# A change to a kernel

A Trainium2 kernel in raw Bass. Each change is traced through the code before it is run; then its result is given, and at the end why.

## The inputs

From the reference program:

~~~python
D_MODEL = 1024
BATCH = 1
SEQ = 512
DEPTH = 1
CHUNK = 64
EPS = 1e-6
MLA_HEADS = 8
MLA_Q_RANK = 384
MLA_KV_RANK = 256
MLA_NOPE = 64
MLA_ROPE = 32
MLA_V = 64
MLA_QK = MLA_NOPE + MLA_ROPE
ROPE_THETA = 10000.0
Q_BLOCK = 128
RWKV_HEADS = 8
RWKV_HEAD = 64
RWKV_DIM = RWKV_HEADS * RWKV_HEAD
W_LORA = 64
A_LORA = 64
G_LORA = 128
LN_X_EPS = 64e-5
MIX_WIDTH = MLA_HEADS * MLA_V + RWKV_DIM
MLA_COLS = MLA_Q_RANK + MLA_KV_RANK + MLA_ROPE
RWKV_COLS = 3 * RWKV_DIM + W_LORA + A_LORA + G_LORA
IN_COLS = MLA_COLS + RWKV_COLS
MLA_SPLITS = (MLA_Q_RANK, MLA_Q_RANK + MLA_KV_RANK)
RWKV_SPLITS = (RWKV_DIM, 2 * RWKV_DIM, 3 * RWKV_DIM, 3 * RWKV_DIM + W_LORA, 3 * RWKV_DIM + W_LORA + A_LORA)
PEER_HEADS = 8
N_KEYS = 128
N_EXPERTS = N_KEYS * N_KEYS
PEER_DQ = 256
PEER_DHALF = PEER_DQ // 2
PEER_TOPK = 16
TOK_BLOCK = 128
CONV_CH = D_MODEL // 2
CONV_K = 31
CONV_GROUPS = 8
POOL_CH = D_MODEL // 2
POOL_WINDOWS = (2, 4, 8, 16)
N_POOL_GROUPS = len(POOL_WINDOWS)
FFN_K = 3
def setup_inputs(seed=0):
    out = dict(first_inputs(seed))
    for name, value in second_inputs(seed + 1).items():
        if name != "x":
            out[name + "_2"] = value
    return out
def setup_inputs(seed=0):
    import zlib
    import numpy as np
    out = dict(_drawn_inputs(seed))
    spreads = {}
    factors = {'g_cq': 2.83,
     'g_qnorm': 2.874,
     'g_knorm': 3.053,
     'g_attn_out': 9.706,
     'w2': 2.963,
     'a0': 2.846,
     'ln_x_w': 14.013,
     'ln_x_b': 13.756,
     'g_ffn': 8.037,
     'b_ada_2': 8.0,
     'b_dw_a_2': 8.0,
     'ln_a_g_2': 200.0,
     'ln_a_b_2': 200.0,
     'pool_scale_2': 164.107,
     'ln1_b_2': 2.854,
     'b_dw_f_2': 27.502,
     'ln2_b_2': 2.831}
    for name, (base, spread) in spreads.items():
        noise = np.random.default_rng([zlib.crc32(name.encode()), seed]).standard_normal(out[name].shape)
        drawn = base * np.exp(spread * noise) if base else spread * noise
        out[name] = __import__('jax').numpy.asarray(drawn.astype(out[name].dtype))
    for name, factor in factors.items():
        out[name] = (out[name] * factor).astype(out[name].dtype)
    return out
~~~

## The kernel

This version passes the check below. Parts that the changes do not touch are left out, as marked.

~~~python
from contextlib import ExitStack
import numpy as np
import concourse.bass as bass
from concourse import mybir
ALU = mybir.AluOpType
ACT = mybir.ActivationFunctionType
F32 = mybir.dt.float32
I32 = mybir.dt.int32
U32 = mybir.dt.uint32
AX = mybir.AxisListType.X
P = 128
S = 512
NT = S // P
D = 1024
KD = D // P
EPS = 1e-6
LN_EPS = 1e-5
H = 8
DQK = 96
DN = 64
DR = 32
HALF = DR // 2
QR = 384
KVR = 256
MLA_COLS = QR + KVR + DR
RD = 512
RM = RD // P
LN_X_EPS = 64e-5
KAPPA = float(np.exp(-0.5))
LEVELS = 7
NK = 128
TOPK = 16
NSEL = H * TOPK
RING = 8
CONV_K = 31
POOL = (2, 4, 8, 16)
D_FF = 2816
NF = D_FF // P
ALPHA = 2.0 ** 0.25
ADA_EARLY = 4
ADD_AT, NORM_AT, TURN_AT, EXP_AT = 2, (6, 10, 14), 24, 112
STEPS = 32
SELECT_AT = [15 + 3 * i for i in range(STEPS)]
GATES_AT = 120
CH = 4096
NWR = 3
JOBS = [
    ("hT", 4, 4), ("pm", 4, 4), ("cT", 3, 2), ("q", 4, 4), ("kv", 4, 4), ("qkT", 12, 8),
    ("att", 40, 64), ("pr", 2, 0), ("lora", 12, 0), ("kn", 0, 4), ("bonus", 0, 1),
    ("tok", 4, 8),
    ("inv0", 28, 48), ("inv1", 28, 48), ("chain", 12, 28),
    ("yT", 8, 4), ("wo", 4, 12), ("pq", 8, 8), ("s", 16, 0), ("ada", 8, 0),
    ("modc", 0, 1), ("acc", 8, 8), ("in2", 24, 4), ("ln", 0, 2), ("pw", 0, 8),
    ("yb", 0, 8), ("wout", 4, 12), ("up", 44, 0), ("down", 4, 4), ("end", 0, 0),
]
FIRST_A, FIRST_D = {}, {}
_a = _d = 0
for _name, _na, _nd in JOBS:
    FIRST_A[_name], FIRST_D[_name] = _a, _d
    _a, _d = _a + _na, _d + _nd
PR_EARLY, PR_IN_ATT = 4, 12
def pr_after(u):
    m = PR_EARLY + (u - 2) // 3
    return m if (u - 2) % 3 == 0 and PR_EARLY <= m < PR_IN_ATT else None
def unit_job(u):
    return FIRST_A["att"] + u + sum(pr_after(v) is not None for v in range(u))
def pr_job(m):
    if m < PR_EARLY:
        return FIRST_A["qkT"] + m
    return FIRST_A["att"] + 4 * (m - PR_EARLY) + 3 if m < PR_IN_ATT else FIRST_A["pr"] + m - PR_IN_ATT
def _cols(items):
    at, n = {}, 0
    for name, w in items:
        at[name] = (n, n + w)
        n += w
    return at, n
CONST, NCONST = _cols([("ident", P), ("ones", P), ("zero", P), ("lowrow", P), ("negrow", P),
                       ("level", LEVELS * P), ("strict", P), ("incl", P), ("heads", P), ("head2", 2),
                       ("invfreq", HALF), ("iota", TOPK), ("cnt", 4 * 16)])
VECS = [("g_mix", 8), ("mu", 14), ("g_cq", 3), ("g_ckv", 2), ("w0", 4), ("a0", 4), ("k_k", 4), ("k_a", 4),
        ("r_k", 4), ("c", 8), ("b_mod", 32), ("w_conv", 4 * CONV_K), ("b_conv", 4), ("ln_a_g", 4),
        ("ln_a_b", 4), ("pool_scale", 8), ("w_ff", 44 * 3), ("b_ff", 44)]
VEC, NVEC = _cols(VECS)
ROW1, NROW1 = _cols([("g_q", DQK), ("g_k", DQK), ("g_attn", RD), ("ln_x_w", RD), ("ln_x_b", RD)])
ROW2, NROW2 = _cols([("b_g1", D), ("b_g2", D), ("ln1_g", D), ("ln1_b", D), ("ln2_g", D), ("ln2_b", D)])
def constants():
    c = np.zeros((P, NCONST), np.float32)
    def put(name, v):
        a, b = CONST[name]
        c[:, a:b] = v
    i, j = np.arange(P)[:, None], np.arange(P)[None, :]
    put("ident", i == j)
    put("ones", 1.0)
    lev = [((j & (1 << l)) > 0) & ((i & (1 << l)) == 0) & ((i >> (l + 1)) == (j >> (l + 1)))
           for l in range(LEVELS)]
    put("level", np.concatenate(lev, 1))
    put("strict", i < j)
    put("incl", i <= j)
    put("heads", (i // 64) == (j // 64))
# ... lines 100 to 107 left out
def build(nc, x, pos, cst, vec, row1, gffn, row2, w_in, w_uq, w_uk, w_uv, lora, w_o, w_pq, keys, uv,
          w_ada, w_in2, w_pw, w_pool, w_out, w_up, w_down, out):
    with ExitStack() as ctx:
        def sb(name, shape, dt=F32):
            return ctx.enter_context(nc.sbuf_tensor(name, shape, dt))
        X = sb("X", [P, NT, D])
        HN = sb("HN", [P, NT, D])
        HT = sb("HT", [P, KD, S])
        WR = sb("WR", [P, NWR, CH])
        AR = sb("AR", [P, 22784])
        C = sb("C", [P, NCONST])
        V = sb("V", [P, NVEC])
        RW = sb("RW", [P, 2048])
        SC = sb("SC", [P, 1240])
        PA = ctx.enter_context(nc.psum_tensor("PA", [P, 4, 512], F32))
        PD = ctx.enter_context(nc.psum_tensor("PD", [P, 4, 512], F32))
        def cc(name):
            return C[:, CONST[name][0]:CONST[name][1]]
        def vv(name, m=None):
            a, b = VEC[name]
            return V[:, a:b] if m is None else V[:, a + m:a + m + 1]
        def r1(name):
            return RW[:, ROW1[name][0]:ROW1[name][1]]
        def ar(a, n, *dims):
            v = AR[:, a:a + n]
            if len(dims) == 1:
                return v.rearrange("p (a b) -> p a b", a=dims[0])
            if len(dims) == 2:
                return v.rearrange("p (a b c) -> p a b c", a=dims[0], b=dims[1])
            return v
        ident = cc("ident")
        LV = cc("level").rearrange("p (l n) -> p l n", l=LEVELS)
        names = ["a_full", "a_free", "d_full", "d_free", "dve", "act",
                 "in_x", "in_const", "in_gffn", "in_row2", "out_done",
                 "xn", "xn2", "xn3", "xn4",
                 "cn", "qk_normed", "smax", "probs", "raw_used", "lora_in", "prt",
                 "kx_sq", "rkk", "rexp", "rhat",
                 "ct", "x1t", "tmid", "ycomb",
                 "topk", "idx", "dots", "geluv", "gates", "gelu", "gated", "diag", "uv_used", "csil",
                 "bufs", "conv", "convsq", "silu_in", "silu", "pooled", "merged",
                 "lnx", "upraw_used", "gelu_in", "ff", "fin", "row2free",
                 "peer_clear", "sscan", "Lm", "ffgelu", "var", "rstd"]
        s = {}
        for nm in names:
            s[nm] = ctx.enter_context(nc.semaphore(nm))
        w_sem = [ctx.enter_context(nc.semaphore(f"w_slot{i}")) for i in range(NWR)]
        uv_full = [ctx.enter_context(nc.semaphore(f"uv_full{i}")) for i in range(RING)]
        n = {nm: 0 for nm in names}
        def tell(ins, name):
            n[name] += 1
            ins.then_inc(s[name], 1)
        QK = ar(0, 6144).rearrange("p (t g d) -> p t g d", t=NT, g=2 * H)
        QKT = ar(6144, 8192, 2 * H)
        VA = ar(14336, 2048, NT)
        CT = ar(16384, 2560, 5)
        PM = ar(18944, 2688, NT)
        PB = ar(18944, 1024, 2)
        PT = ar(19968, 1024, 2)
        RT, KT, VT, LT = (ar(2048 * i, 2048, 4) for i in range(4))
        SG, CS, AT, KK, GT, E1, E2 = (ar(2048 * i, 2048, 4) for i in range(4, 11))
        RAW = ar(16384, 4 * 513, 4)
        VTOK = HT[:, 0:4, :]
        KTOK, BTOK = SG, CS
        MT, CTL, XI, ZI = VT, LT, E1, E2
        def XT(h):
            return HT[:, 4 + h, :] if h < 4 else WR[:, 0, 512 * (h - 4):512 * (h - 4) + 512]
        MATS = [ar(4096, 3072).rearrange("p (m h n) -> p m h n", m=3, h=H),
                ar(18432, 3072).rearrange("p (m h n) -> p m h n", m=3, h=H)]
        FS = [ar(4096 + 3072, 1024, 2), ar(18432 + 3072, 1024, 2)]
        UV = AR[:, 0:RING * 2048].rearrange("p (r n) -> p r n", r=RING)
        QPT = ar(0, 8192, 16)
        SS = [HT[:, 0:4, :].rearrange("p a b -> p (a b)"), HT[:, 4:8, :].rearrange("p a b -> p (a b)"),
              ar(16384, 2048), ar(18432, 2048)]
        CAND = ar(20480, 2048)
        GF = ar(20480, 1024)
        SGA = ar(0, 2048, 4)
        PO = ar(0, 2048, 4)
        YAP = ar(2048, 4 * 542, 4)
        UP = ar(4216, 4 * 528, 4)
        CV = ar(6328, 2048, 4)
        GA = ar(8376, 4096, 8)
        GB = ar(12472, 4096, 8)
        R2 = ar(16600, NROW2)
        MG = HT
        EQ = VT
        SILU = ar(8192, 1024, 8)
        MODROW = ar(9216, 4096)
        FT = ar(0, NF * S, NF)
        HT4 = ar(11264, 4096, 8)
        UR = HN.rearrange("p a b -> p (a b)")[:, 0:4 * 514].rearrange("p (a b) -> p a b", a=4)
        UC = HT[:, 0:4, :]
        sc_at = [0]
        def small(w, dt=F32):
            a = sc_at[0]
            sc_at[0] += w
            assert sc_at[0] <= 1240, sc_at[0]
            v = SC[:, a:a + w]
            return v if dt is F32 else v.bitcast(dt)
# ... lines 206 to 219 left out
        tmid = small(512)
# ... lines 221 to 227 left out
        DG = lvl[:, 0:1024].rearrange("p (r n) -> p r n", r=RING)
        GATE = lvl[:, 1024:1280].rearrange("p (r n) -> p r n", r=2)
        IDX = C[:, CONST["lowrow"][0]:CONST["negrow"][1]].rearrange("p (r n) -> p r n", r=2).bitcast(U32)
        DOT = small(RING)
        GEL = small(RING)
        csil2 = small(8)
        ffst = small(14 * NT)
        chunks = []
        def col_chunk(w, c0, w_cols, chan, job, k=KD):
            chunks.append((k * w_cols, w[:, c0:c0 + w_cols].rearrange("(k p) n -> p k n", p=P), k, chan, job))
        col_chunk(w_in, 0, 512, "a", FIRST_A["pm"] + 3)
# ... lines 239 to 267 left out
        s_down = ctx.enter_context(nc.semaphore("down_chunk"))
        CNUM = {}
        at = 0
# ... lines 271 to 276 left out
        def chunk(pe, number, k=None):
            cols, _, kk, _, _ = chunks[number]
            pe.wait_ge(w_sem[number % NWR], 16 * (number // NWR + 1))
            return WR[:, number % NWR, 0:cols].rearrange("p (k n) -> p k n", k=k or kk)
        block = ctx.enter_context(nc.Block())
        @block.sync
        def _(sp):
# ... lines 284 to 289 left out
            def load(i):
                cols, src, k, _, _ = chunks[i]
                if i >= NWR:
                    _, _, _, chan, job = chunks[i - NWR]
                    if chan == "down":
                        sp.wait_ge(s_down, job + 1)
                    else:
                        sp.wait_ge(s[chan + "_full"], job + 1)
                dst = WR[:, i % NWR, 0:cols]
                if len(src.shape) == 3:
                    dst = dst.rearrange("p (k n) -> p k n", k=k)
                sp.dma_start(dst, src).then_inc(w_sem[i % NWR], 16)
            for i in range(len(chunks)):
                load(i)
                if i == CNUM["pq"]:
                    sp.wait_ge(s["d_free"], FIRST_D["wo"])
                    sp.dma_start(GF, gffn).then_inc(s["in_gffn"], 16)
                if i == CNUM["wout"]:
# ... lines 308 to 314 left out
        def _(pe):
            cnt = {"a": 0, "d": 0}
            def bank(chan):
                j = cnt[chan]
                cnt[chan] += 1
                if j >= 4:
                    pe.wait_ge(s[chan + "_free"], j - 3)
                return (PA if chan == "a" else PD)[:, j % 4, :]
            def full(chan, ins):
                ins.then_inc(s[chan + "_full"], 1)
            def transposes(chan, srcs, rows=P, cols=P):
                b = bank(chan)
                for i, src in enumerate(srcs):
                    ins = nc.tensor.transpose(b[0:cols, rows * i:rows * i + rows], src, ident[0:rows, 0:rows])
                full(chan, ins)
            def product(chan, pairs, w=512, rows=P):
                b = bank(chan)[0:rows, 0:w]
                for i, (lhsT, rhs) in enumerate(pairs):
                    ins = nc.tensor.matmul(b, lhsT, rhs, start=(i == 0), stop=(i == len(pairs) - 1))
                full(chan, ins)
            def turn_block(ready, t, chans):
                pe.wait_ge(s[ready], t + 1)
                for i in range(2):
                    transposes(chans[i], [HN[:, t, P * k:P * k + P] for k in range(4 * i, 4 * i + 4)])
            def turn(ready, count=1):
                for k in range(KD):
                    if k == 0:
                        pe.wait_ge(s[ready], NT * count)
                    transposes("ad"[k % 2], [HN[:, t, P * k:P * k + P] for t in range(NT)])
            pe.wait_ge(s["in_const"], 64)
            turn("xn")
            pe.wait_ge(s["a_free"], FIRST_A["pm"])
            pe.wait_ge(s["d_free"], FIRST_D["pm"])
            w0_, w1_ = chunk(pe, 0), chunk(pe, 1)
            for t in range(NT):
# ... lines 350 to 355 left out
            pe.wait_ge(s["a_free"], FIRST_A["q"])
            pe.wait_ge(s["d_free"], FIRST_D["q"])
            uq = chunk(pe, CNUM["uq"])
            for t in range(NT):
# ... lines 360 to 366 left out
            def projection(m):
                w = chunk(pe, CNUM["pr"] + m // 4)
                product("a", [(w[:, k, P * (m % 4):P * (m % 4) + P], HT[:, k, :]) for k in range(KD)])
# ... lines 370 to 374 left out
            pe.wait_ge(s["a_free"], FIRST_A["att"])
            pe.wait_ge(s["d_free"], FIRST_D["att"])
            units = [(t, h) for t in range(NT) for h in range(H)]
            for u in range(len(units) + 2):
# ... lines 379 to 390 left out
                if u >= 2:
                    t, h = units[u - 2]
                    pe.wait_ge(s["d_free"], FIRST_D["att"] + (1 if u == 2 else 2 * (u - 2)))
                    product("d", [(PT[:, (u - 2) % 2, P * j:P * j + P], VA[:, j, 64 * h:64 * h + 64])
                                  for j in range(t + 1)], 64)
# ... lines 396 to 419 left out
            for t in range(NT):
                transposes("d", [VT[:, m, P * t:P * t + P] for m in range(4)])
            pe.wait_ge(s["rhat"], 4)
            for t in range(NT):
                transposes("a", [KT[:, m, P * t:P * t + P] for m in range(4)])
                transposes("d", [AT[:, m, P * t:P * t + P] for m in range(4)])
            for grp in range(2):
                fa, fd = FIRST_A[f"inv{grp}"], FIRST_D[f"inv{grp}"]
                if grp == 0:
                    pe.wait_ge(s["a_free"], fa)
                    pe.wait_ge(s["d_free"], fd)
                for q in range(4):
                    h = 4 * grp + q
                    o = 64 * (h % 2)
                    b = bank("d")
                    for c in range(NT):
                        sl = slice(P * c, P * c + P)
                        ins = nc.tensor.matmul(b[:, sl], AT[o:o + 64, h // 2, sl], KK[o:o + 64, h // 2, sl],
                                               start=True, stop=True)
                    full("d", ins)
                for q in range(4):
                    pe.wait_ge(s["x1t"], 4 * grp + q + 1)
                    transposes("a", [XT(4 * grp + q)[:, P * c:P * c + P] for c in range(NT)])
                for lev in range(1, LEVELS):
                    last = lev == LEVELS - 1
                    for q in range(4):
                        if lev == 1:
                            pe.wait_ge(s["a_free"], fa + q + 1)
                        else:
                            pe.wait_ge(s["d_free"], fd + 4 + 8 * (lev - 2) + 2 * q + 2)
                        pe.wait_ge(s["ct"], 24 * grp + 4 * (lev - 1) + q + 1)
                        b = bank("a")
                        for c in range(NT):
                            sl = slice(P * c, P * c + P)
                            ins = nc.tensor.matmul(b[:, sl], CTL[:, q, sl], XI[:, q, sl], start=True, stop=True)
                        full("a", ins)
                    for q in range(4):
                        xt = XT(4 * grp + q)
                        pe.wait_ge(s["a_free"], fa + 4 * lev + q + 1)
                        b = bank("d")
                        for c in range(NT):
                            sl = slice(P * c, P * c + P)
                            ins = nc.tensor.matmul(b[:, sl], ZI[:, q, sl], xt[:, sl], start=True, stop=True)
                        full("d", ins)
                        if not last:
                            b = bank("d")
                            for c in range(NT):
                                sl = slice(P * c, P * c + P)
                                ins = nc.tensor.matmul(b[:, sl], xt[:, sl], ZI[:, q, sl], start=True, stop=True)
                            full("d", ins)
            fa, fd = FIRST_A["chain"], FIRST_D["chain"]
            def matrices(c):
                sl = slice(P * c, P * c + P)
                for left, right in ((KT, KK), (KT, RT), (AT, RT)):
                    for odd in range(2):
                        b = bank("d")
                        o = 64 * odd
                        for q in range(4):
                            ins = nc.tensor.matmul(b[:, P * q:P * q + P], left[o:o + 64, q, sl],
                                                   right[o:o + 64, q, sl], start=True, stop=True)
                        full("d", ins)
            matrices(0)
            pe.wait_ge(s["d_free"], fd)
            pe.wait_ge(s["tmid"], 1)
            for c in range(NT):
                sl = slice(P * c, P * c + P)
                mat, f_, sk_ = MATS[c % 2], FS[c % 2][:, 0, :], FS[c % 2][:, 1, :]
                heads = [(h, slice(64 * h, 64 * h + 64)) for h in range(H)]
                pe.wait_ge(s["d_free"], fd + 7 * c + 6)
                b = bank("a")
                for h, hv in heads:
# ... lines 491 to 493 left out
                if c + 1 < NT:
                    matrices(c + 1)
                pe.wait_ge(s["a_free"], fa + 3 * c + 1)
                b = bank("a")
                for h, hv in heads:
                    ins = nc.tensor.matmul(b[:, hv], XT(h)[:, sl], f_[:, hv], start=True, stop=True)
                full("a", ins)
                pe.wait_ge(s["a_free"], fa + 3 * c + 2)
                b = bank("d")
                for pr in range(4):
# ... lines 504 to 514 left out
            def modulation(w):
                product("a", [(SILU[:, k, :], w[:, k, :]) for k in range(KD)])
            pe.wait_ge(s["csil"], 8)
            for i in range(ADA_EARLY):
                modulation(chunk(pe, CNUM["ada_early"] + i))
            pe.wait_ge(s["ycomb"], NT)
            for t in range(NT):
                turn_block("ycomb", t, "ad")
            pe.wait_ge(s["a_free"], FIRST_A["wo"])
            pe.wait_ge(s["d_free"], FIRST_D["wo"])
            w = [chunk(pe, CNUM["wo"] + half) for half in range(2)]
            for t in range(NT):
# ... lines 527 to 531 left out
            pe.wait_ge(s["a_free"], FIRST_A["pq"])
            pe.wait_ge(s["d_free"], FIRST_D["pq"])
            for m in range(16):
                w = chunk(pe, CNUM["pq"] + m // 4)
                product("ad"[m % 2], [(w[:, k, P * (m % 4):P * (m % 4) + P], HT[:, k, :]) for k in range(KD)])
            pe.wait_ge(s["a_free"], FIRST_A["s"])
            pe.wait_ge(s["d_free"], FIRST_D["ada"])
            kw = chunk(pe, CNUM["keys"], 16)
            for t in range(NT):
# ... lines 541 to 571 left out
            pe.wait_ge(s["a_free"], FIRST_A["in2"])
            pe.wait_ge(s["d_free"], FIRST_D["in2"])
            for i in range(7):
                w = chunk(pe, CNUM["in2"] + i)
# ... lines 576 to 598 left out
            pe.wait_ge(s["a_free"], FIRST_A["up"])
            pe.wait_ge(s["d_free"], FIRST_D["up"])
            for i in range(11):
                w = chunk(pe, CNUM["up"] + i)
# ... lines 603 to 605 left out
            def down(w, i, kk, t):
                k = 4 * i + kk
                for half in range(2):
                    ins = nc.tensor.matmul(banks[half][t], FT[:, k, P * t:P * t + P],
                                           w[:, kk, 512 * half:512 * half + 512],
                                           start=(k == 0), stop=(k == NF - 1))
                    if k == NF - 1:
                        full("ad"[half], ins)
# ... lines 614 to 627 left out
        def _(act):
            A = nc.scalar.activation
            def take():
                j = n["a_free"]
                act.wait_ge(s["a_full"], j + 1)
                return PA[:, j % 4, :]
            def link():
                act.wait_ge(s["act"], n["act"])
            def turned(dst, scale=None, bias=None):
                for k in range(0, KD, 2):
                    tell(A(dst[:, k, :], take(), ACT.Identity, scale=scale(k) if scale else 1.0,
                           bias=bias(k) if bias else 0.0), "a_free")
            def turned_block(dst, t, k0, scale=None, bias=None):
                b = take()
                if scale is None:
                    tell(nc.scalar.copy(dst[:, k0:k0 + 4, P * t:P * t + P],
                                        b.rearrange("p (k n) -> p k n", k=4)), "a_free")
                    return
                for i in range(4):
                    k = k0 + i
                    tell(A(dst[:, k, P * t:P * t + P], b[:, P * i:P * i + P], ACT.Identity, scale=scale(k),
                           bias=bias(k)), "a_free" if i == 3 else "act")
            def roots(*tiles):
                for v in tiles:
                    act.wait_ge(s["var"], n["rstd"] + 1)
                    tell(A(v, v, ACT.Sqrt), "rstd")
            def ffv(t):
                return ffst[:, 14 * t + 13:14 * t + 14]
# ... lines 656 to 672 left out
            def raw(m):
                b = take()
                if m == 0:
                    act.wait_ge(s["raw_used"], 1)
                if m >= 4:
                    act.wait_ge(s["raw_used"], m - 2)
                tell(nc.scalar.copy(RAW[:, m % 4, 1:513], b), "a_free")
# ... lines 680 to 685 left out
            for t in range(NT):
                for h in range(H):
# ... lines 688 to 690 left out
                    if u >= 2:
                        act.wait_ge(s["d_full"], FIRST_D["att"] + (1 if u == 2 else 2 * u - 4))
                    tell(A(PB[:, u % 2, 0:nk], b[:, 0:nk], ACT.Exp, bias=nmax[:, u:u + 1], scale=DQK ** -0.5,
                           accum_out=rsum[:, u:u + 1]), "probs")
# ... lines 695 to 713 left out
            act.wait_ge(s["Lm"], 2)
            act.wait_ge(s["d_full"], FIRST_D["tok"])
            tell(A(E1[:, :, :], CS[:, :, :], ACT.Exp, scale=-KAPPA), "rexp")
            tell(A(E2[:, :, :], CS[:, :, :], ACT.Exp, scale=KAPPA), "rexp")
            act.wait_ge(s["Lm"], 3)
            act.wait_ge(s["d_full"], FIRST_D["tok"] + 4)
            tell(A(EQ[:, :, :], SG[:, :, :], ACT.Exp, scale=-KAPPA), "rexp")
            act.wait_ge(s["rexp"], n["rexp"])
            for t in range(NT):
                tell(nc.scalar.copy(KTOK[:, t, :], take()), "a_free")
            for grp in range(2):
                for q in range(4):
                    tell(nc.scalar.copy(XI[:, q, :], take()), "a_free")
                for lev in range(1, LEVELS):
                    for q in range(4):
                        b = take()
                        if lev > 1:
                            act.wait_ge(s["d_full"], FIRST_D[f"inv{grp}"] + 4 + 8 * (lev - 2) + 2 * q + 2)
                        tell(nc.scalar.copy(ZI[:, q, :], b), "a_free")
            for c in range(NT):
                for dst in (FS[c % 2][:, 0, :], FS[c % 2][:, 1, :], HN[:, c, 512:1024]):
                    tell(nc.scalar.copy(dst, take()), "a_free")
# ... lines 736 to 743 left out
            def modulation(i):
                b = take()
                if i // 2 in (2, 5):
                    g = (0 if i < 6 else 1024) + 512 * (i % 2)
                    tell(nc.scalar.copy(RW[:, g:g + 512], b), "a_free")
                else:
                    r = i if i < 4 else i - 2
                    tell(nc.scalar.copy(MODROW[0:1, 512 * r:512 * r + 512], b[0:1, :]), "a_free")
# ... lines 752 to 767 left out
            def gate_exp(t):
                act.wait_ge(s["topk"], t + 1)
                tell(A(GATE[:, t % 2, :], GATE[:, t % 2, :], ACT.Exp), "geluv")
            def turned_both(t):
                for k0 in (0, 4):
                    turned_block(HT, t, k0, lambda k: modc[:, 8 + k:9 + k], lambda k: modc[:, k:k + 1])
# ... lines 774 to 830 left out
        def _(dve):
            tt, ts, stt = nc.vector.tensor_tensor, nc.vector.tensor_scalar, nc.vector.scalar_tensor_tensor
            ttr = nc.vector.tensor_tensor_reduce
            def take():
                j = n["d_free"]
                dve.wait_ge(s["d_full"], j + 1)
                return PD[:, j % 4, :]
            def link(ins=None, name="dve"):
                if ins is not None:
                    tell(ins, name)
                dve.wait_ge(s[name], n[name])
            def rstd(dst, scale, eps):
                w = dst.shape[-1]
                r_, v_ = root[:, 0:w], root[:, 16:16 + w]
                link(ts(v_, dst, scale, eps, ALU.mult, ALU.add))
                tell(nc.vector.tensor_copy(dst, v_), "var")
                dve.wait_ge(s["rstd"], n["var"])
                link(nc.vector.reciprocal(r_, dst))
                link(tt(v_, v_, r_, ALU.mult))
                link(stt(v_, v_, -0.5, r_, ALU.mult, ALU.mult))
                link(stt(dst, v_, 1.5, r_, ALU.add, ALU.mult))
            def turned_block(dst, t, scale=None, bias=None):
                b = take()
                if scale is None:
                    tell(nc.vector.tensor_copy(dst[:, 4:8, P * t:P * t + P],
                                               b.rearrange("p (k n) -> p k n", k=4)), "d_free")
                    return
                for k in range(4, 8):
                    tell(ts(dst[:, k, P * t:P * t + P], b[:, P * (k - 4):P * (k - 4) + P], scale(k), bias(k),
                            ALU.mult, ALU.add), "d_free" if k == 7 else "dve")
            def turned(dst, scale=None, bias=None):
                for k in range(1, KD, 2):
                    b = take()
                    if bias:
                        tell(ts(dst[:, k, :], b, scale(k), bias(k), ALU.mult, ALU.add), "d_free")
                    elif scale:
                        tell(ts(dst[:, k, :], b, scale(k), None, ALU.mult), "d_free")
                    else:
                        tell(nc.vector.tensor_copy(dst[:, k, :], b), "d_free")
            def rms_rows(ready):
                for t in range(NT):
                    link(ttr(HN[:, t, :], X[:, t, :], X[:, t, :], 1.0, 0.0, ALU.mult, ALU.add, st_a[:, t:t + 1]))
                rstd(st_a[:, 0:NT], 1.0 / D, EPS)
                for t in range(NT):
                    tell(ts(HN[:, t, :], X[:, t, :], st_a[:, t:t + 1], None, ALU.mult), ready)
            def rms_row(ready, t, gain):
                link(ttr(HN[:, t, :], X[:, t, :], X[:, t, :], 1.0, 0.0, ALU.mult, ALU.add, st_a[:, t:t + 1]))
                rstd(st_a[:, t:t + 1], 1.0 / D, EPS)
                tell(stt(HN[:, t, :], X[:, t, :], st_a[:, t:t + 1], gain, ALU.mult, ALU.mult), ready)
# ... lines 880 to 882 left out
            TWO_PI = [6.28125, 0.0019350051879882812, 3.0199159819567e-07]
            MAGIC = 12582912.0
# ... lines 885 to 904 left out
                tell(nc.vector.tensor_copy(PM[:, t, 512:672], take()[:, 0:160]), "d_free")
            dve.wait_ge(s["a_free"], FIRST_A["cT"])
            dve.wait_ge(s["d_free"], n["d_free"])
            TMP = HN[:, 0:2, :].rearrange("p a b -> p (a b)")
            dve.wait_ge(s["a_full"], FIRST_A["pm"])
            dve.wait_ge(s["d_full"], FIRST_D["pm"])
            st = st_a[:, 8:16]
            for t in range(NT):
# ... lines 913 to 931 left out
                tell(nc.vector.tensor_copy(VA[:, t, :], take()), "d_free")
# ... lines 933 to 959 left out
                tell(nc.vector.tensor_copy(QKT[0:DQK, g, :], take()[0:DQK, :]), "d_free")
            def mix(m):
                dst = (RT, KT, VT, LT)[m // 4][:, m % 4, :]
                dve.wait_ge(s["a_free"], pr_job(m) + 1)
                raw = RAW[:, m % 4, :]
                link(tt(dst, raw[:, 0:512], raw[:, 1:513], ALU.subtract))
                link(stt(dst, dst, vv("mu", m), raw[:, 1:513], ALU.mult, ALU.add), "raw_used")
                tell(dve.nop(), "prt")
            units = [(t, h) for t in range(NT) for h in range(H)]
            for u in range(len(units) + 2):
                if u < len(units):
                    t, h = units[u]
                    nk = P * (t + 1)
                    dve.wait_ge(s["a_full"], unit_job(u) + 1)
                    b = PA[:, unit_job(u) % 4, 0:nk]
                    link(nc.vector.tensor_reduce(nmax[:, u:u + 1], b, AX, ALU.max))
                    tell(ts(nmax[:, u:u + 1], nmax[:, u:u + 1], -DQK ** -0.5, None, ALU.mult), "smax")
                if 1 <= u <= len(units):
                    t, h = units[u - 1]
                    b = take()
                    if u >= 3:
                        dve.wait_ge(s["d_full"], FIRST_D["att"] + 2 * (u - 3) + 3)
                    tell(nc.vector.tensor_copy(PT[:, (u - 1) % 2, 0:P * (t + 1)], b[:, 0:P * (t + 1)]), "d_free")
                if u >= 2:
# ... lines 984 to 1002 left out
            for m in range(4):
                dve.wait_ge(s["rstd"], n["var"] - 3 + m)
                link(nc.vector.reciprocal(E2[:, m, :], E2[:, m, :]))
                link(tt(KK[:, m, :], KK[:, m, :], E2[:, m, :], ALU.mult))
            dve.wait_ge(s["a_free"], FIRST_A["lora"] + 12)
            omk = st_a[:, 40:44]
            link(ts(omk, vv("k_a"), -1.0, 1.0, ALU.mult, ALU.add))
# ... lines 1010 to 1015 left out
            tell(nc.vector.tensor_copy(bon[:, :], b[:, 0:32]), "d_free")
# ... lines 1017 to 1037 left out
                tell(nc.vector.tensor_copy(VTOK[:, t, :], take()), "d_free")
# ... lines 1039 to 1045 left out
            link(tt(KK[:, :, :], KK[:, :, :], EQ[:, :, :], ALU.mult), "rhat")
            for t in range(NT):
                tell(nc.vector.tensor_copy(BTOK[:, t, :], take()), "d_free")
            def by_chunk(z):
                return z.rearrange("p (c n) -> p c n", c=NT)
            def mask(m_):
                return m_.unsqueeze(1).broadcast_to([P, NT, P])
            for grp in range(2):
                fa = FIRST_A[f"inv{grp}"]
                dve.wait_ge(s["a_free"], fa)
                dve.wait_ge(s["d_free"], n["d_free"])
                if grp == 0:
                    dve.wait_ge(s["rhat"], 4)
                    tell(nc.vector.memset(tmid[:, :], 0.0), "tmid")
                for q in range(4):
                    b = take()
                    tell(tt(by_chunk(MT[:, q, :]), by_chunk(b), mask(cc("strict")), ALU.mult), "d_free")
                dve.wait_ge(s["d_free"], n["d_free"])
                for q in range(4):
                    xt = by_chunk(XT(4 * grp + q))
                    link(tt(xt, by_chunk(MT[:, q, :]), mask(LV[:, 0, :]), ALU.mult))
                    link(tt(xt, xt, mask(ident), ALU.add), "x1t")
                for q in range(4):
                    tell(tt(by_chunk(CTL[:, q, :]), by_chunk(MT[:, q, :]), mask(LV[:, 1, :]), ALU.mult), "ct")
                for lev in range(1, LEVELS):
                    for q in range(4):
                        xt = XT(4 * grp + q)
                        b = take()
                        if lev < LEVELS - 1:
                            dve.wait_ge(s["d_full"], n["d_free"] + 2)
                        tell(tt(xt, xt, b, ALU.add), "d_free")
                        if lev < LEVELS - 1:
                            b = take()
                            tell(tt(XI[:, q, :], XI[:, q, :], b, ALU.add), "d_free")
                            dve.wait_ge(s["a_full"], fa + 4 * lev + q + 1)
                            tell(tt(by_chunk(CTL[:, q, :]), by_chunk(MT[:, q, :]), mask(LV[:, lev + 1, :]),
                                    ALU.mult), "ct")
            def attention_norm(t):
                o3 = HN[:, t, 0:512].rearrange("p (h d) -> p h d", h=H)
                t3 = lvl[:, 0:512].rearrange("p (h d) -> p h d", h=H)
                st = st_a[:, 16:24]
                link(tt(t3, o3, o3, ALU.mult))
                link(nc.vector.tensor_reduce(st, t3, AX, ALU.add))
                rstd(st, 1.0 / 64, EPS)
                link(tt(o3, o3, st.unsqueeze(2).broadcast_to([P, H, 64]), ALU.mult))
                link(tt(HN[:, t, 0:512], HN[:, t, 0:512], r1("g_attn"), ALU.mult))
            def output_norm(t):
                dve.wait_ge(s["a_free"], FIRST_A["chain"] + 3 * t + 3)
                g_ = lvl[:, 0:512]
                h3 = lambda z: z.rearrange("p (h d) -> p h d", h=H)
# ... lines 1096 to 1110 left out
            def matrices(c):
                for m, mk in enumerate(("strict", "incl", "incl")):
                    for odd in range(2):
                        b = take()
                        tell(tt(MATS[c % 2][:, m, odd:H:2, :], by_chunk(b), mask(cc(mk)), ALU.mult),
                             "d_free")
            dve.wait_ge(s["d_free"], n["d_free"])
            matrices(0)
            for c in range(NT):
                if c + 1 < NT:
                    matrices(c + 1)
                b = take()
                dve.wait_ge(s["a_full"], FIRST_A["chain"] + 3 * c + 3)
                for pr in range(4):
                    f2 = slice(P * pr, P * pr + P)
# ... lines 1126 to 1144 left out
            for m in range(1, 16, 2):
                tell(nc.vector.tensor_copy(QPT[:, m, :], take()), "d_free")
            def top_sixteen(part, vals, idx, src, width, first, last):
                for g in range(first, last):
                    sg_ = src[:, width * g:width * g + width]
# ... lines 1150 to 1204 left out
            def gates(t):
                dve.wait_ge(s["geluv"], t + 1)
                g3 = GATE[:, t % 2, :].rearrange("p (h k) -> p h k", h=H)
                link(nc.vector.tensor_reduce(gmx[:, 0:8], g3, AX, ALU.add))
                link(nc.vector.reciprocal(gmx[:, 8:16], gmx[:, 0:8]))
                link(tt(g3, g3, gmx[:, 8:16].unsqueeze(2).broadcast_to([P, H, TOPK]), ALU.mult), "gates")
# ... lines 1211 to 1251 left out
            def added(t):
                for half in range(2):
                    b = take()
                    xs = X[:, t, 512 * half:512 * half + 512]
                    link(tt(xs, xs, b, ALU.add), "d_free")
# ... lines 1257 to 1340 left out
            def r2(name):
                return R2[:, ROW2[name][0]:ROW2[name][1]]
# ... lines 1343 to 1356 left out
            def gated(j):
                dve.wait_ge(s["ffgelu"], j + 1)
                v_ = UC[:, 2 * (j % 2), :]
                link(tt(FT[:, j, :], v_, UC[:, 2 * (j % 2) + 1, :], ALU.mult), "ff")
# ... lines 1361 to 1397 left out
def kernel(**inputs):
# ... lines 1399 to 1402 left out
    def f(name):
        return _np.asarray(inputs[name])
    def cols(v):
        return _np.ascontiguousarray(_np.asarray(v).reshape(-1, P).T)
    def rows(*vs):
        return _np.ascontiguousarray(_np.broadcast_to(_np.concatenate([_np.asarray(v).reshape(-1) for v in vs])[None], (P, sum(_np.asarray(v).size for v in vs))))
# ... lines 1409 to 1417 left out
    lora = _np.concatenate([_np.concatenate([f("w2")[0], f("a2")[0]], 0), f("g2")[0]], 1)
# ... lines 1419 to 1433 left out
    args = [nc.dram_tensor(k, v.shape, _mybir.dt.from_np(v.dtype), kind="ExternalInput").ap()
            for k, v in arrays.items()]
    out = nc.dram_tensor("out_0", (S, D), F32, kind="ExternalOutput").ap()
# ... lines 1437 to 1440 left out
~~~

## The check

Each version is built for the chip and then run in the instruction-level simulator with its race detector on. The run must end, and the outputs must be finite and agree with the reference within bounds. A version can fail by a data race, a semaphore race, a deadlock, NaN or inf, wrong values, a read of memory that it has not written, or a refusal by the build. The simulator fills memory that was never written with NaN and refuses most reads of bytes that still belong to an earlier tile.

## Change 1, to the kernel above

~~~diff
--- before.py
+++ after.py
@@ -48,7 +48,7 @@
     ("hT", 4, 4), ("pm", 4, 4), ("cT", 3, 2), ("q", 4, 4), ("kv", 4, 4), ("qkT", 12, 8),
     ("att", 40, 64), ("pr", 2, 0), ("lora", 12, 0), ("kn", 0, 4), ("bonus", 0, 1),
     ("tok", 4, 8),
-    ("inv0", 28, 48), ("inv1", 28, 48), ("chain", 12, 28),
+    ("inv", 32, 48), ("chain", 12, 28),
     ("yT", 8, 4), ("wo", 4, 12), ("pq", 8, 8), ("s", 16, 0), ("ada", 8, 0),
     ("modc", 0, 1), ("acc", 8, 8), ("in2", 24, 4), ("ln", 0, 2), ("pw", 0, 8),
     ("yb", 0, 8), ("wout", 4, 12), ("up", 44, 0), ("down", 4, 4), ("end", 0, 0),
@@ -92,8 +92,10 @@
     put("ident", i == j)
     put("ones", 1.0)
     lev = [((j & (1 << l)) > 0) & ((i & (1 << l)) == 0) & ((i >> (l + 1)) == (j >> (l + 1)))
-           for l in range(LEVELS)]
-    put("level", np.concatenate(lev, 1))
+           for l in range(LEVELS - 1)]
+    lev += [lev[0].T, i == j]
+    lev = [np.concatenate([m[0:64, 0:64], m[64:128, 64:128]], 0) for m in lev]
+    put("level", np.pad(np.concatenate(lev, 1), ((0, 0), (0, LEVELS * P - 64 * len(lev)))))
     put("strict", i < j)
     put("incl", i <= j)
     put("heads", (i // 64) == (j // 64))
@@ -136,13 +138,14 @@
                 return v.rearrange("p (a b c) -> p a b c", a=dims[0], b=dims[1])
             return v
         ident = cc("ident")
-        LV = cc("level").rearrange("p (l n) -> p l n", l=LEVELS)
+        LV = cc("level").rearrange("p (l n) -> p l n", n=64)
+        LOW0, IDENT2 = LV[:, LEVELS - 1, :], LV[:, LEVELS, :]
         names = ["a_full", "a_free", "d_full", "d_free", "dve", "act",
                  "in_x", "in_const", "in_gffn", "in_row2", "out_done",
                  "xn", "xn2", "xn3", "xn4",
                  "cn", "qk_normed", "smax", "probs", "raw_used", "lora_in", "prt",
                  "kx_sq", "rkk", "rexp", "rhat",
-                 "ct", "x1t", "tmid", "ycomb",
+                 "ct", "x1", "xp", "tmid", "ycomb",
                  "topk", "idx", "dots", "geluv", "gates", "gelu", "gated", "diag", "uv_used", "csil",
                  "bufs", "conv", "convsq", "silu_in", "silu", "pooled", "merged",
                  "lnx", "upraw_used", "gelu_in", "ff", "fin", "row2free",
@@ -169,8 +172,13 @@
         VTOK = HT[:, 0:4, :]
         KTOK, BTOK = SG, CS
         MT, CTL, XI, ZI = VT, LT, E1, E2
+        XP = HT[:, 4:8, :]
+        XTS = WR[:, 0, :].rearrange("p (q c n) -> p q c n", q=4, n=P)
+        UR64 = HN[0:64, :, 512:1024]
+        BY_HALF = [0, 2, 4, 6, 1, 3, 5, 7]
         def XT(h):
-            return HT[:, 4 + h, :] if h < 4 else WR[:, 0, 512 * (h - 4):512 * (h - 4) + 512]
+            a = 512 * BY_HALF.index(h)
+            return WR[:, 0, a:a + 512]
         MATS = [ar(4096, 3072).rearrange("p (m h n) -> p m h n", m=3, h=H),
                 ar(18432, 3072).rearrange("p (m h n) -> p m h n", m=3, h=H)]
         FS = [ar(4096 + 3072, 1024, 2), ar(18432 + 3072, 1024, 2)]
@@ -423,50 +431,48 @@
             for t in range(NT):
                 transposes("a", [KT[:, m, P * t:P * t + P] for m in range(4)])
                 transposes("d", [AT[:, m, P * t:P * t + P] for m in range(4)])
-            for grp in range(2):
-                fa, fd = FIRST_A[f"inv{grp}"], FIRST_D[f"inv{grp}"]
-                if grp == 0:
-                    pe.wait_ge(s["a_free"], fa)
-                    pe.wait_ge(s["d_free"], fd)
+            fa, fd = FIRST_A["inv"], FIRST_D["inv"]
+            pe.wait_ge(s["a_free"], fa)
+            pe.wait_ge(s["d_free"], fd)
+            def half_blocks(chan, pairs, upper=False):
+                b = bank(chan)
+                for i in range(8):
+                    for o in ((0,) if upper else (0, 64)):
+                        lhsT, rhs, at = pairs(i, o)
+                        ins = nc.tensor.matmul(b[at:at + 64, 64 * i:64 * i + 64], lhsT, rhs, start=True, stop=True)
+                full(chan, ins)
+            def token_block(z, q, i, o):
+                h = BY_HALF[2 * q + i // 4]
+                hd, tok = 64 * (h % 2), P * (i % 4) + o
+                return z[hd:hd + 64, h // 2, tok:tok + 64]
+            def block(z, q, i, o):
+                return z[o:o + 64, q, 64 * i:64 * i + 64]
+            for q in range(4):
+                half_blocks("a", lambda i, o: (token_block(AT, q, i, o), token_block(KK, q, i, o), o))
+                half_blocks("d", lambda i, o: (token_block(KK, q, i, o), token_block(AT, q, i, o), o))
+            for q in range(4):
+                half_blocks("a", lambda i, o: (token_block(AT, q, i, 0), token_block(KK, q, i, 64), 0), True)
+            for lev in range(1, LEVELS - 1):
+                top = lev == LEVELS - 2
                 for q in range(4):
-                    h = 4 * grp + q
-                    o = 64 * (h % 2)
-                    b = bank("d")
-                    for c in range(NT):
-                        sl = slice(P * c, P * c + P)
-                        ins = nc.tensor.matmul(b[:, sl], AT[o:o + 64, h // 2, sl], KK[o:o + 64, h // 2, sl],
-                                               start=True, stop=True)
-                    full("d", ins)
+                    if lev == 1:
+                        pe.wait_ge(s["x1"], q + 1)
+                    else:
+                        pe.wait_ge(s["d_free"], fd + 4 + 8 * (lev - 2) + 2 * q + 2)
+                    pe.wait_ge(s["ct"], 4 * (lev - 1) + q + 1)
+                    half_blocks("a", lambda i, o: (block(CTL, q, i, o), block(XI, q, i, o), o))
                 for q in range(4):
-                    pe.wait_ge(s["x1t"], 4 * grp + q + 1)
-                    transposes("a", [XT(4 * grp + q)[:, P * c:P * c + P] for c in range(NT)])
-                for lev in range(1, LEVELS):
-                    last = lev == LEVELS - 1
-                    for q in range(4):
-                        if lev == 1:
-                            pe.wait_ge(s["a_free"], fa + q + 1)
-                        else:
-                            pe.wait_ge(s["d_free"], fd + 4 + 8 * (lev - 2) + 2 * q + 2)
-                        pe.wait_ge(s["ct"], 24 * grp + 4 * (lev - 1) + q + 1)
-                        b = bank("a")
-                        for c in range(NT):
-                            sl = slice(P * c, P * c + P)
-                            ins = nc.tensor.matmul(b[:, sl], CTL[:, q, sl], XI[:, q, sl], start=True, stop=True)
-                        full("a", ins)
-                    for q in range(4):
-                        xt = XT(4 * grp + q)
-                        pe.wait_ge(s["a_free"], fa + 4 * lev + q + 1)
-                        b = bank("d")
-                        for c in range(NT):
-                            sl = slice(P * c, P * c + P)
-                            ins = nc.tensor.matmul(b[:, sl], ZI[:, q, sl], xt[:, sl], start=True, stop=True)
-                        full("d", ins)
-                        if not last:
-                            b = bank("d")
-                            for c in range(NT):
-                                sl = slice(P * c, P * c + P)
-                                ins = nc.tensor.matmul(b[:, sl], xt[:, sl], ZI[:, q, sl], start=True, stop=True)
-                            full("d", ins)
+                    if lev == 1:
+                        pe.wait_ge(s["xp"], q + 1)
+                    pe.wait_ge(s["a_free"], fa + 8 + 4 * (lev - 1) + q + 1)
+                    half_blocks("d", lambda i, o: (block(ZI, q, i, o), block(XP, q, i, o), o))
+                    half_blocks("d", lambda i, o: (block(XP, q, i, o), block(ZI, q, i, o), o), top)
+            for q in range(4):
+                pe.wait_ge(s["d_free"], fd + 4 + 8 * (LEVELS - 3) + 2 * q + 2)
+                half_blocks("a", lambda i, o: (UR64[:, q, 64 * i:64 * i + 64], block(XI, q, i, 0), 64), True)
+            for q in range(4):
+                pe.wait_ge(s["a_free"], fa + 8 + 4 * (LEVELS - 2) + q + 1)
+                half_blocks("d", lambda i, o: (block(ZI, q, i, 64), XTS[64:128, q, i, 64:128], 0), True)
             fa, fd = FIRST_A["chain"], FIRST_D["chain"]
             def matrices(c):
                 sl = slice(P * c, P * c + P)
@@ -480,7 +486,7 @@
                         full("d", ins)
             matrices(0)
             pe.wait_ge(s["d_free"], fd)
-            pe.wait_ge(s["tmid"], 1)
+            pe.wait_ge(s["tmid"], 2)
             for c in range(NT):
                 sl = slice(P * c, P * c + P)
                 mat, f_, sk_ = MATS[c % 2], FS[c % 2][:, 0, :], FS[c % 2][:, 1, :]
@@ -721,15 +727,17 @@
             act.wait_ge(s["rexp"], n["rexp"])
             for t in range(NT):
                 tell(nc.scalar.copy(KTOK[:, t, :], take()), "a_free")
-            for grp in range(2):
+            for q in range(4):
+                tell(nc.scalar.copy(MT[:, q, :], take()), "a_free")
+            for q in range(4):
+                tell(nc.scalar.copy(UR64[:, q, :], take()[0:64, :]), "a_free")
+            for lev in range(1, LEVELS):
+                rows = slice(0, P) if lev < LEVELS - 1 else slice(64, P)
                 for q in range(4):
-                    tell(nc.scalar.copy(XI[:, q, :], take()), "a_free")
-                for lev in range(1, LEVELS):
-                    for q in range(4):
-                        b = take()
-                        if lev > 1:
-                            act.wait_ge(s["d_full"], FIRST_D[f"inv{grp}"] + 4 + 8 * (lev - 2) + 2 * q + 2)
-                        tell(nc.scalar.copy(ZI[:, q, :], b), "a_free")
+                    b = take()
+                    if lev > 1:
+                        act.wait_ge(s["d_full"], FIRST_D["inv"] + 4 + 8 * (lev - 2) + 2 * q + 2)
+                    tell(nc.scalar.copy(ZI[rows, q, :], b[rows, :]), "a_free")
             for c in range(NT):
                 for dst in (FS[c % 2][:, 0, :], FS[c % 2][:, 1, :], HN[:, c, 512:1024]):
                     tell(nc.scalar.copy(dst, take()), "a_free")
@@ -1046,40 +1054,52 @@
             link(tt(KK[:, :, :], KK[:, :, :], EQ[:, :, :], ALU.mult), "rhat")
             for t in range(NT):
                 tell(nc.vector.tensor_copy(BTOK[:, t, :], take()), "d_free")
+            fa, fd = FIRST_A["inv"], FIRST_D["inv"]
+            def blocks(z):
+                return z.rearrange("p (c n) -> p c n", c=8)
+            def mask64(m_):
+                return m_.unsqueeze(1).broadcast_to([P, 8, 64])
+            dve.wait_ge(s["d_free"], n["d_free"])
+            dve.wait_ge(s["rhat"], 4)
+            dve.wait_ge(s["a_free"], FIRST_A["lora"] + 12)
+            tell(nc.vector.memset(XTS[64:128, :, :, 0:64], 0.0), "tmid")
+            tell(nc.vector.memset(tmid[:, :], 0.0), "tmid")
+            for q in range(4):
+                b = take()
+                link(tt(blocks(XI[:, q, :]), blocks(b), mask64(LOW0), ALU.mult), "d_free")
+                tell(tt(blocks(XI[:, q, :]), blocks(XI[:, q, :]), mask64(IDENT2), ALU.add), "x1")
+            for q in range(4):
+                dve.wait_ge(s["a_free"], fa + q + 1)
+                tell(tt(blocks(CTL[:, q, :]), blocks(MT[:, q, :]), mask64(LV[:, 1, :]), ALU.mult), "ct")
+                link(tt(blocks(XP[:, q, :]), blocks(MT[:, q, :]), mask64(LV[:, 0, :]), ALU.mult))
+                link(tt(blocks(XP[:, q, :]), blocks(XP[:, q, :]), mask64(IDENT2), ALU.add), "xp")
+            for lev in range(1, LEVELS - 1):
+                top = lev == LEVELS - 2
+                for q in range(4):
+                    b = take()
+                    if top:
+                        dve.wait_ge(s["d_full"], n["d_free"] + 2)
+                        for o in (0, 64):
+                            rows = slice(o, o + 64)
+                            tell(tt(XTS[rows, q, :, rows], blocks(XP[rows, q, :]), blocks(b[rows, :]), ALU.add),
+                                 "dve" if o == 0 else "d_free")
+                        b = take()
+                        tell(tt(XI[0:64, q, :], XI[0:64, q, :], b[0:64, :], ALU.add), "d_free")
+                        dve.wait_ge(s["dve"], n["dve"])
+                    else:
+                        dve.wait_ge(s["d_full"], n["d_free"] + 2)
+                        tell(tt(XP[:, q, :], XP[:, q, :], b, ALU.add), "d_free")
+                        b = take()
+                        tell(tt(XI[:, q, :], XI[:, q, :], b, ALU.add), "d_free")
+                        dve.wait_ge(s["a_full"], fa + 8 + 4 * (lev - 1) + q + 1)
+                        tell(tt(blocks(CTL[:, q, :]), blocks(MT[:, q, :]), mask64(LV[:, lev + 1, :]), ALU.mult), "ct")
+            for q in range(4):
+                b = take()
+                tell(nc.vector.tensor_copy(XTS[0:64, q, :, 64:128], blocks(b[0:64, :])), "d_free")
             def by_chunk(z):
                 return z.rearrange("p (c n) -> p c n", c=NT)
             def mask(m_):
                 return m_.unsqueeze(1).broadcast_to([P, NT, P])
-            for grp in range(2):
-                fa = FIRST_A[f"inv{grp}"]
-                dve.wait_ge(s["a_free"], fa)
-                dve.wait_ge(s["d_free"], n["d_free"])
-                if grp == 0:
-                    dve.wait_ge(s["rhat"], 4)
-                    tell(nc.vector.memset(tmid[:, :], 0.0), "tmid")
-                for q in range(4):
-                    b = take()
-                    tell(tt(by_chunk(MT[:, q, :]), by_chunk(b), mask(cc("strict")), ALU.mult), "d_free")
-                dve.wait_ge(s["d_free"], n["d_free"])
-                for q in range(4):
-                    xt = by_chunk(XT(4 * grp + q))
-                    link(tt(xt, by_chunk(MT[:, q, :]), mask(LV[:, 0, :]), ALU.mult))
-                    link(tt(xt, xt, mask(ident), ALU.add), "x1t")
-                for q in range(4):
-                    tell(tt(by_chunk(CTL[:, q, :]), by_chunk(MT[:, q, :]), mask(LV[:, 1, :]), ALU.mult), "ct")
-                for lev in range(1, LEVELS):
-                    for q in range(4):
-                        xt = XT(4 * grp + q)
-                        b = take()
-                        if lev < LEVELS - 1:
-                            dve.wait_ge(s["d_full"], n["d_free"] + 2)
-                        tell(tt(xt, xt, b, ALU.add), "d_free")
-                        if lev < LEVELS - 1:
-                            b = take()
-                            tell(tt(XI[:, q, :], XI[:, q, :], b, ALU.add), "d_free")
-                            dve.wait_ge(s["a_full"], fa + 4 * lev + q + 1)
-                            tell(tt(by_chunk(CTL[:, q, :]), by_chunk(MT[:, q, :]), mask(LV[:, lev + 1, :]),
-                                    ALU.mult), "ct")
             def attention_norm(t):
                 o3 = HN[:, t, 0:512].rearrange("p (h d) -> p h d", h=H)
                 t3 = lvl[:, 0:512].rearrange("p (h d) -> p h d", h=H)
~~~

### Trace

1. The hunks in order.
- JOBS: `inv0`/`inv1` (28 a, 48 d each) become `inv` (32, 48).
- Constants: six level masks, `lev[0].T` and `i == j`, each stacked as two 64x64 halves, padded to 896 columns.
- Views: `LV` with n=64, `LOW0`, `IDENT2`. Semaphores: `x1t` out, `x1` and `xp` in.
- Buffers: `XP` is HT[:,4:8], `XTS` is all of WR slot 0, `UR64` is HN[0:64,:,512:1024]; `XT(h)` is reordered by `BY_HALF`.
- PE: 64-wide half-block products. The wait on `tmid` becomes 2.
- ACT: copies to `MT`, `UR64`, `ZI`.
- DVE: memsets, masks, updates of XP/XI/XTS, final copy.

2. Job counts. PE channel a: 4 diagonal, 4 upper, levels 1..5 times 4 = 20, final 4, giving 32. ACT takes 4 + 4 + 6·4 = 32. PE channel d: 4 + 5·4·2 + 4 = 48. DVE takes 4 + 40 + 4 = 48. All agree. The totals drop by 24 and 48, both multiples of 4, so later banks `j % 4` keep their places.

3. Constants. Eight masks of 64 columns are 512; the pad is 896 − 512 = 384. `LV` has 14 slices; index 6 is `lev[0].T`, index 7 the identity. DVE uses masks 0, 1 and `lev + 1` for lev 1..4, so up to 5. Each exists.

4. Is the algebra kept? MT holds the diagonal blocks of AT^T KK, in rows o and columns 64i. It carries no strict mask, but every use multiplies it by an upper level mask. The d product swaps the operands, so XI = transposed block · LOW0 + I, the transpose of XP. ZI = CTL^T XI; XP gains ZI^T XP and XI gains XP^T ZI, as the old code did. The last level needs X1^T U X2^T. The a product with lhsT `UR64` and rhs `block(XI, q, i, 0)` gives U^T X1 at rows 64; the d product with lhsT `block(ZI, q, i, 64)` and rhs `XTS[64:128, q, i, 64:128]` gives X1^T U X2^T at rows 0. The copy puts it in `XTS[0:64, q, :, 64:128]`. Correct.

5. Head layout. XTS has c = 4096/(4·128) = 8. Block i of pair q is head `BY_HALF[2*q + i//4]`, chunk i % 4. Its column is 1024q + 128i. `XT(h)` starts at 512·index(h), which is 512(2q + i//4); adding 128(i%4) gives the same column. The chain reads `XT(h)[:, sl]` rightly.

6. Is all of XTS written? Lower left by the memset, the two diagonal halves at top level, upper right by the final copy. The memset and the o=0 write signal `tmid` and `dve`; PE waits `tmid` 2, and DVE waits `n["dve"]` before later increments of `d_free`. PE waits `d_free` at FIRST_D["chain"] before the chain. No unwritten quarter remains.

7. PSUM rows read. Upper jobs write rows 0..63 and ACT copies `take()[0:64, :]`. Level 6 writes rows 64..127 and ACT reads those. The top second product writes rows 0..63 and DVE reads `b[0:64, :]`. The final `"d"` products write rows 0..63 and DVE copies `b[0:64, :]`; the other jobs write both halves. Each start=True product is complete alone, so cleared bits lose no sum.

8. Do row tiles collide in a bank? In the token products both heads of pair q have one parity (0,2; 4,6; 1,3; 5,7), hence one row tile, with outputs in different column tiles. In `block` products row tile 0 writes quadrants 0-1 and row tile 64 writes quadrants 2-3. The Trainium skill's PSUM page measures the error between row tiles on one bank × quadrant, though it quotes the vendor's wording per bank. These quadrants are disjoint, so the measured collision is not met; the vendor wording leaves some risk.

9. Level counts. PE level 1 needs `x1` q+1 and `ct` q+1. Level 2, q=0 needs `d_free` fd+6 and `ct` 5: DVE raised the first with its two level 1 adds and the second after `a_full` fa+9, the product that read CTL. Level 5, q=3 needs `ct` 20: 4 initial plus 4 levels of 4. The d products wait `a_free` fa+8+4(lev−1)+q+1, which is exactly ACT's ZI copy. The last wait, fa+28+q+1, matches too.

10. Can it deadlock? PE issues all four a products of a level before its d products. At d pair q=2 it needs the banks of q=0, freed by DVE after `d_full` +2, both already issued. DVE's following wait on `a_full` names a product issued earlier. ACT's level 2 copy waits for level 1's d pair of the same q, also issued earlier. At top level DVE waits only for the two products and for `dve`. The cycle does not close.

11. Overwrites. ACT writes MT over VT/EQ: PE waited `rhat` 4 before, and the job reached `a_full`, so DVE's last EQ read is over. ZI is rewritten only after `d_full` of the pair that read it. XP is updated after `n["d_free"] + 2`, so after both readers. XI is read by DVE in level 1 after `x1`: that completion reaches DVE through PE's wait, ACT's copy and the d product. MATS[1] covers XI and ZI, and `dve.wait_ge(s["d_free"], n["d_free"])` precedes it, with PE's final products finished. UR64 is overwritten by ACT only at chain job +3, behind the matmuls that read it; the skill's TensorE page says matmuls complete in program order.

12. Top level: two DVE reads of one bank, only the second raising `d_free`. The first output starts in quadrant 0, the second in quadrant 2. By the skill's VectorE page an instruction whose output starts in another quadrant than the last is held until earlier ones finish. On the chip that closes the early release, and the `d_free` increment is on the later of the two DVE instructions.

13. WR slot 0 doubles its use from 2048 to 4096 columns, and DVE writes it earlier. `dve.wait_ge(s["a_free"], FIRST_A["lora"] + 12)` puts the write after the last lora product was evacuated, so after the projection and lora weights were read. The release of the slot to the next load is in left-out chunk lines; the old XT heads 4..7 already needed slot 0 until the same chain products.

14. Legality. Matmul operands share start partitions 0 or 64, and outputs start at 0 or 64. No two-SBUF-input DVE operation mixes quadrants: the half-row adds take one operand from PSUM. The local `block` in PE shadows the Block only inside that function; the decorators use it from the outer scope. UR64 sits in HN columns that the chain overwrites anyway.

15. Forecast: no fault was found on the printed lines. The riskiest new access is XTS over the whole of slot 0, closed by the wait for `FIRST_A["lora"] + 12`; next is the two-row-tile bank, closed by disjoint quadrants. The version should pass.

Verdict before the run: it passes the check (chance of passing: 83 in 100).

### Result

The version passed the check. It also gave the right result on a Trainium2 chip.

## Why change 1 passed

A near version failed with a data race:

~~~text
PsumBankConflict: PSUM bank conflict (core 0): PE WRITE(PA) and the earlier PE WRITE(PA) both use PSUM bank 1, partitions 0-31, and nothing orders them: the earlier instruction is PE instruction #643 and engine PE is only synchronized with PE instructions through #636. PSUM collision: two Tensor Engine matmuls from different row tiles (stationary operands at SBUF partitions 0 and 64, tiling mode 64x64) write the same PSUM bank quadrant (partitions 0-63 and 0-63) without ordering. The PE array runs different row tiles of one tiling mode concurrently; on trn2 this is NRT error 1004 (PSUM_COLLISION) at 4 or more fp32 columns per matmul and silently wrong sums at 1-2 columns.
[cut]
~~~

From that version to this one:

~~~diff
--- before.py
+++ after.py
@@ -176,6 +176,8 @@
         XTS = WR[:, 0, :].rearrange("p (q c n) -> p q c n", q=4, n=P)
         UR64 = HN[0:64, :, 512:1024]
+        BY_HALF = [0, 2, 4, 6, 1, 3, 5, 7]
         def XT(h):
-            return WR[:, 0, 512 * h:512 * h + 512]
+            a = 512 * BY_HALF.index(h)
+            return WR[:, 0, a:a + 512]
         MATS = [ar(4096, 3072).rearrange("p (m h n) -> p m h n", m=3, h=H),
                 ar(18432, 3072).rearrange("p (m h n) -> p m h n", m=3, h=H)]
@@ -441,6 +443,7 @@
                 full(chan, ins)
             def token_block(z, q, i, o):
-                hd, tok = 64 * (i // 4), P * (i % 4) + o
-                return z[hd:hd + 64, q, tok:tok + 64]
+                h = BY_HALF[2 * q + i // 4]
+                hd, tok = 64 * (h % 2), P * (i % 4) + o
+                return z[hd:hd + 64, h // 2, tok:tok + 64]
             def block(z, q, i, o):
                 return z[o:o + 64, q, 64 * i:64 * i + 64]
~~~

The easiest place to break was the packing of two heads into one PSUM bank. `half_blocks` takes one bank and issues sixteen independent matmuls, or eight with `upper`. The row tile follows the operands' start partition, and the column tile follows `at`.

In the passing version `h = BY_HALF[2 * q + i // 4]` pairs heads 0,2; 4,6; 1,3; 5,7. `hd = 64 * (h % 2)` is then constant within a bank, so each token product bank sees one row tile.

The near version used `hd = 64 * (i // 4)`. Blocks 0 to 3 ran from partition 0 and blocks 4 to 7 from partition 64, both writing the same output rows. The message names this: a PE write against the earlier PE #643, bank 1, row tiles 0 and 64, partitions 0-63 both. FIRST_A["inv"] is 89 and 89 % 4 is 1, so the pair likely lies in the first diagonal `"a"` job.

The rule is in the message and on the PSUM page: writes from different row tiles of one tiling mode to one bank and quadrant need ordering, and queue order does not give it. `XT` uses the same `BY_HALF.index(h)`, so the chain still finds each head.

The level products do mix row tiles in a bank, but `at` equals `o`, so their quadrants are disjoint.

The trace in hindsight. The forecast was right. Step 8 decided it, by checking head parity per bank. It is false in one part: "In `block` products row tile 0 writes quadrants 0-1 and row tile 64 writes quadrants 2-3". That holds for the level products. The final `"a"` product reads partitions 0-63 and writes at 64, and the final `"d"` product reads from 64 and writes at 0; each of those banks has one row tile, so they are safe.
Step 11 is false in "MATS[1] covers XI and ZI": MATS[1] spans columns 18432 to 21504 and ZI spans 20480 to 22528, so `FS[1]` covers the second half.
The chip's right result settles the doubt in step 8 about different quadrants of one bank, for this program. Step 13 rested partly on left-out chunk lines.

To carry over. When a change packs small matmuls from operands at partitions 0 and 64 into one PSUM bank, list the row tile and output quadrants of every matmul in that bank, and check that no two row tiles of one tiling mode write one quadrant without ordering.
